# A change to a kernel

A Trainium2 kernel in raw Bass. Each change is traced through the code before it is run; then its result is given, and at the end why.

## The inputs

From the reference program:

~~~python
D_MODEL = 1024
BATCH = 1
SEQ = 512
DEPTH = 2
N_MIXERS = 2
HEAD_DIM = 64
ROPE_THETA = 10000.0
NORM_EPS = 1e-6
Q_BLOCK = 128
NSA_Q_HEADS = D_MODEL // HEAD_DIM
NSA_KV_HEADS = 4
NSA_GROUP = NSA_Q_HEADS // NSA_KV_HEADS
CMP_BLOCK = 32
CMP_STRIDE = 16
CMP_HIDDEN = 4 * HEAD_DIM
SEL_BLOCK = 64
SEL_TOPK = 8
SEL_Q_CHUNK = 32
NSA_WINDOW = 512
NSA_IN = NSA_Q_HEADS * HEAD_DIM + 6 * NSA_KV_HEADS * HEAD_DIM + 3 * NSA_Q_HEADS
SWA_Q_HEADS = D_MODEL // HEAD_DIM
SWA_KV_HEADS = 2
SWA_GROUP = SWA_Q_HEADS // SWA_KV_HEADS
SWA_WINDOW = 128
SWA_IN = SWA_Q_HEADS * HEAD_DIM + 2 * SWA_KV_HEADS * HEAD_DIM
MLP_HIDDEN = 4 * D_MODEL
DEPTH_2 = 1
N_MEM = 256
MIX_WIDTH = D_MODEL
POOL_WIDTH = MIX_WIDTH // 2
POOL_GROUPS = 4
POOL_GROUP_DIM = POOL_WIDTH // POOL_GROUPS
POOL_WINDOWS = (2, 4, 8, 16)
GLA_VALUE_WIDTH = MIX_WIDTH - POOL_WIDTH
GLA_KEY_WIDTH = GLA_VALUE_WIDTH // 2
GLA_HEADS = 4
GLA_DK = GLA_KEY_WIDTH // GLA_HEADS
GLA_DV = GLA_VALUE_WIDTH // GLA_HEADS
def setup_inputs(seed=0):
    out = dict(first_inputs(seed))
    for name, value in second_inputs(seed + 1).items():
        if name != "x":
            out[name + "_2"] = value
    return out
def setup_inputs(seed=0):
    import zlib
    import numpy as np
    out = dict(_drawn_inputs(seed))
    spreads = {}
    factors = {'nsa_phi_b1': 8.0,
     'nsa_phi_b2': 4.213,
     'swa_sinks': 4.701,
     'norm_mix_w_2': 2.809,
     'pool_scale_2': 6.114,
     'gk_b_2': 5.683,
     'gla_norm_w_2': 7.009,
     'norm_xattn_w_2': 8.0,
     'norm_mem_w_2': 8.0,
     'norm_ffn_w_2': 3.079,
     'ffn_conv_b_2': 26.8}
    for name, (base, spread) in spreads.items():
        noise = np.random.default_rng([zlib.crc32(name.encode()), seed]).standard_normal(out[name].shape)
        drawn = base * np.exp(spread * noise) if base else spread * noise
        out[name] = __import__('jax').numpy.asarray(drawn.astype(out[name].dtype))
    for name, factor in factors.items():
        out[name] = (out[name] * factor).astype(out[name].dtype)
    return out
~~~

## The kernel

This version passes the check below. Parts that the changes do not touch are left out, as marked.

~~~python
from contextlib import ExitStack
import concourse.bass as bass
import numpy as np
from concourse import mybir
F32 = mybir.dt.float32
F32R = mybir.dt.float32r
I32 = mybir.dt.int32
ALU = mybir.AluOpType
ACT = mybir.ActivationFunctionType
X = mybir.AxisListType.X
P = 128
D = 1024
S = 512
DC = D // P
# ... lines 15 to 19 left out
MEM = 256
MC = MEM // P
KB = 1024
NEG = -1.0e30
RING = 4
# ... lines 25 to 30 left out
UNITS_KV = 16
UNITS_Q = 8
# ... lines 33 to 35 left out
STAGES = (("nsa_in", UNITS_NSA_IN), ("phi", UNITS_PHI), ("nsa_out", UNITS_OUT), ("mlp0", UNITS_MLP),
          ("swa_in", UNITS_SWA_IN), ("swa_out", UNITS_OUT), ("mlp1", UNITS_MLP),
          ("mix_in", UNITS_MIX_IN), ("mix_out", UNITS_OUT), ("xq", UNITS_Q), ("kv", UNITS_KV),
          ("xo", UNITS_OUT), ("ffn", UNITS_FFN))
FIRST = {}
_n = 0
for _name, _count in STAGES:
    FIRST[_name] = _n
    _n += _count
UNITS = _n
SMALL = (("ones", P), ("ident", P), ("diag", P), ("prev", P), ("cmp_add", SC * P),
         ("inv", 1), ("cT", DC), ("ada_b", 96), ("norm_g", 64), ("pe", 32), ("b1", 4), ("b2k", 1), ("b2v", HD),
         ("w2", 4 * HD), ("sinks", HEADS), ("norm_mix", DC), ("norm_xattn", DC), ("norm_mem", DC),
         ("norm_ffn", DC), ("norm_final", DC), ("pool_scale", 4), ("gk_b", 2), ("gla_norm", 1),
         ("conv_w", 3 * 44), ("conv_b", 44), ("pool_w", 4 * P), ("gk_w2", 256), ("invcnt", 4 * 16),
         ("tri", HD), ("quarter", 4))
COL = {}
_n = 0
for _name, _count in SMALL:
    COL[_name] = (_n, _n + _count)
    _n += _count
SMALL_COLS = _n
BLOCKS = {"nsa": ((3, 0, 0), (2, 1, 0), (0, 1, 384), (1, 2, 0)), "swa": ((3, 0, 0), (2, 0, 256), (1, 1, 0), (0, 1, 256))}
TURNS = {"nsa": (((0, 0),), ((1, 0), (3, 384)), ((2, 0),)), "swa": (((2, 0), (3, 256)), ((0, 0), (1, 256)))}
COPIES = {"nsa": (("act", 512), ("dve", 512), ("dve", 256)), "swa": (("act", 384), ("dve", 512))}
ORDER = {"nsa": ((0, 0), (0, 1), (1, 0), (1, 1), ("cmp", 0), (0, 2), (0, 3), (1, 2), (1, 3)),
         "swa": ((0, 0), (0, 1), (0, 2), (0, 3))}
def place_of_units():
    n = {name: FIRST[name] for name, _ in STAGES}
    of = list(range(UNITS))
    def stage(name, runs):
        got = [n[name] + a + k for a, count in runs for k in range(count)]
        of[n[name]:n[name] + len(got)] = got
    stage("nsa_in", [(0, 4), (12, 4), (4, 2), (21, 1), (23, 1), (6, 2), (22, 1), (24, 1), (8, 2), (25, 1), (27, 1),
                     (10, 2), (26, 1), (28, 1), (16, 4), (20, 1)])
    stage("swa_in", ((8, 2), (0, 8), (10, 1)))
    stage("mix_in", ((0, 1), (4, 1), (7, 2), (5, 2), (12, 4), (3, 1), (2, 1), (1, 1), (9, 3), (16, 1)))
    for name in ("mlp0", "mlp1"):
# ... lines 74 to 84 stand in the diff
        self.blocks, self.turns, self.copies = BLOCKS[name], TURNS[name], COPIES[name]
        self.works = [(g, kind, j) for g in range(GROUPS) for kind, j in ORDER[name]]
        self.loads = 0 if before is None else GROUPS
        self.pairs = 0 if before is None else 2 * GROUPS
        self.nth0 = 0 if before is None else before.nth_end
        self.values0 = 0 if before is None else len(before.values)
        scores, exps, turned = (0, 0, 0) if before is None else before.ends
        copied = dict(act=0, dve=0) if before is None else dict(before.copied)
        self.t_bank = 3 if self.nsa else 4
        self.scored, self.expd, self.turn, self.copy = [], [], [], []
        self.s_free, self.t_free, self.nth = [], [], []
        last_s, last_t, n = {}, {}, self.nth0
        for w, (g, kind, j) in enumerate(self.works):
            cmp = kind == "cmp"
            banks = (1, 2) if cmp else sorted({self.s_bank(w, b) for _, b, _ in self.blocks})
            self.s_free.append({b: last_s.get(b) for b in banks})
            sc, ex = [], []
            for i, b, _ in ((None, 2, 0),) if cmp else self.blocks:
                scores += 1
                exps += 1
                sc.append(scores)
                ex.append(exps)
                for bank in banks if cmp else (self.s_bank(w, b),):
                    last_s[bank] = ("cmp", 2 * g + 2) if cmp else ("exp", exps)
            if not cmp and not self.nsa:
                exps += 1
                ex.append(exps)
            self.scored.append(sc)
            self.expd.append(ex)
            tb = (2,) if cmp else range(len(self.turns))
            self.t_free.append({b: last_t.get(b) for b in tb})
            tn, cp = {}, {}
            for b in tb:
                turned += 1
                tn[b] = turned
                engine = "act" if cmp else self.copies[b][0]
# ... lines 121 to 128 left out
        self.after, self.values = {}, []
# ... lines 130 to 172 left out
class Count:
# ... lines 174 to 185 left out
    def leave(self, turns):
        assert self.inner == self.per, f"{self.sem}: {self.inner} in a turn, not {self.per}"
# ... lines 188 to 200 left out
def build(nc, src, out):
    ctx = ExitStack()
    sb0 = (nc.sbuf_base + 63) // 64 * 64
    def at(name, kib, shape, dt=F32):
        return nc.alloc_sbuf_tensor_at(name, shape, dt, offset=sb0 + int(kib * KB))
# ... lines 206 to 209 left out
    ps = ctx.enter_context(nc.psum_tensor("ps", [P, 8, S], F32))
# ... lines 211 to 215 left out
    wh = at("wh", 80, [P, RING, DC, P], F32R)
    wl = at("wl", 96, [P, RING, DC, P], F32R)
# ... lines 218 to 232 left out
    w0 = k1 + 2.5
    assert w0 + 68 <= 207.75, w0
# ... lines 235 to 280 left out
    pr = at("pr", 48, [P, 3, 1280])
    pt = at("pt", w0 + 36, [P, 4, 1280])
    prc = at("prc", w0 + 56, [P, S])
    ptc = at("ptc", w0 + 58, [P, S])
    qscr = scratch("qscr", [HEADS, P, S])
    kscr = scratch("kscr", [2, GROUPS, 2, HD, S])
    cscr = scratch("cscr", [2, GROUPS, HD, S])
    kcscr = scratch("kcscr", [GROUPS, 2, P, 32])
    vcscr = scratch("vcscr", [GROUPS, 32, HD])
    trscr = scratch("trscr", [P, 2, S])
    po = at("po", 48, [P, 4, S])
    go = at("go", 56, [P, 4, S])
    mq = at("mq", w0, [P, 2, S])
    mk = at("mk", w0 + 4, [P, 2, S])
    mv = at("mv", w0 + 8, [P, SC, S])
    mr = at("mr", w0 + 16, [P, 4, S])
    lo_g = at("lo_g", w0 + 24, [16, S])
    gl = at("gl", w0 + 26, [P, 2, S])
    gl2 = at("gl2", w0 + 30, [P, 2, S])
    qd = at("qd", w0 + 34, [P, 2, S])
    kd = at("kd", w0 + 38, [P, 2, S])
    ke = at("ke", w0 + 42, [P, 2, S])
    ken = at("ken", w0 + 46, [P, SC, 2 * P])
    stt = at("stt", w0 + 50, [P, 8, 2, P])
    sct = at("sct", w0 + 58, [P, 2, 4, 2, HD])
    dec = at("dec", w0 + 62, [P, 2, 8])
    pd = at("pd", w0 + 62.5, [P, 2, S])
    pick = at("pick", w0 + 66.5, [P, 63])
    gend = at("gend", w0 + 66.75, [P, 2, 8])
    gsq = at("gsq", w0 + 26, [P, 4, S])
    oh = at("oh", w0, [P, DC, S], F32R)
    ol = at("ol", w0 + 38, [P, DC, S], F32R)
    me = at("me", 48, [P, DC, MEM])
    mh = at("mh", w0 + 16, [P, DC, MEM], F32R)
    ml = at("ml", w0 + 24, [P, DC, MEM], F32R)
    msq = at("msq", w0 + 54, [P, DC, MEM])
    xk = at("xk", w0, [P, DC, MEM])
    xv = at("xv", w0 + 8, [P, MC, D])
    xp = at("xp", w0 + 32, [P, 2, MEM])
    xs = at("xs", w0 + 34, [P, 16, 4])
    xq = at("xq", w0 + 38, [P, 4, S])
    xt = at("xt", w0 + 46, [P, 2, MC, S])
    xoh = at("xoh", w0 + 16, [P, DC, S], F32R)
    xol = at("xol", 48, [P, DC, S], F32R)
    uc = at("uc", 48, [P, 2, 2, S])
    ah_f = at("ah_f", 16, [P, DC, S])
    raw_in = [sem(f"raw_in{i}") for i in range(RING)]
    hi_done = sem("hi_done")
    lo_done = sem("lo_done")
    unit_used = sem("unit_used")
    evac = sem("evac")
    v_step = sem("v_step")
    a_step = sem("a_step")
    small_in = sem("small_in")
    x_in = sem("x_in")
    ada_in = [sem(f"ada_in{i}") for i in range(16)]
    first_in = sem("first_in")
    scale_part_made = sem("scale_part_made")
    scale_sum = sem("scale_sum")
    shift_made = sem("shift_made")
    cond_done = sem("cond_done")
    ada_first = sem("ada_first")
    adb_in = [sem(f"adb_in{i}") for i in range(2)]
    adb_used = sem("adb_used")
    adc_in = [sem(f"adc_in{i}") for i in range(RING)]
    adc_used = sem("adc_used")
    ada_sum = sem("ada_sum")
    setup_done = sem("setup_done")
    ang_done = sem("ang_done")
    trig_made = sem("trig_made")
    trig_kept = sem("trig_kept")
    trig_in = sem("trig_in")
    u_made = sem("u_made")
    x_new = sem("x_new")
    x_new_pool = sem("x_new_pool")
    sq_made = sem("sq_made")
    sq_added = sem("sq_added")
    sq_used = sem("sq_used")
    std_made = sem("std_made")
    inv_made = sem("inv_made")
    w_made = sem("w_made")
    z_made = sem("z_made")
# ... lines 363 to 462 left out
    NORMS = ("nsa_in", "mlp0", "swa_in", "mlp1", "mix_in", "mem", "xq", "ffn")
    SHARED = [name for name in NORMS if name not in ("nsa_in", "mem", "xq")]
# ... lines 465 to 507 left out
    def _(sp):
        early = slice(COL["inv"][0], COL["cT"][1])
        sp.dma_start(sm[:, early], src["small"][:, early]).then_inc(first_in, 16)
        sp.dma_start(pos_i[:], src["pos"]).then_inc(first_in, 16)
        def units(a, b):
            for u in range(a, b):
                if u >= RING:
                    sp.wait_ge(lo_done, u - (RING - 1))
# ... lines 516 to 566 left out
        for part in (slice(0, early.start), slice(early.stop, SMALL_COLS)):
# ... lines 568 to 594 left out
        for n in range(2):
            sp.wait_ge(evac, 2 + n + 1)
# ... lines 597 to 622 left out
        units(32, FIRST["nsa_out"] + RING)
# ... lines 624 to 638 left out
        for n in range(ADA_MLP):
            ada_load_mlp(n)
            u = FIRST["nsa_out"] + RING + n
            units(u, u + 1)
        units(FIRST["nsa_out"] + RING + ADA_MLP, FIRST["swa_in"] + RING)
        sp.wait_ge(t_made, 3 * DC)
        sp.dma_start(trig[:], trscr).then_inc(trig_in, 16)
        u = FIRST["swa_in"]
# ... lines 647 to 662 left out
        units(FIRST["swa_out"] + RING, FIRST["mix_out"] + 6)
        sp.wait_ge(pooled, 4)
        sp.dma_start(me[:], src["memT"]).then_inc(x_in, 16)
        units(FIRST["mix_out"] + 6, UNITS)
# ... lines 667 to 671 left out
    def _(pool):
        def low(u, slot):
            pool.wait_ge(hi_done, u + 1)
            nc.gpsimd.tensor_tensor(wl[:, slot], raw[:, slot], wh[:, slot].bitcast(F32), ALU.subtract).then_inc(lo_done, 1)
# ... lines 676 to 736 left out
        over_units(pool, 0, FIRST["nsa_out"] + RING, low)
        attention(PLAN_NSA)
        over_units(pool, FIRST["nsa_out"] + RING, FIRST["mlp0"] + RING, low)
        added_norm(0, "mlp0")
        over_units(pool, FIRST["mlp0"] + RING, FIRST["swa_in"] + RING, low)
        added_norm(1, "swa_in")
        over_units(pool, FIRST["swa_in"] + RING, FIRST["swa_in"] + RING + 9, low)
        attention(PLAN_SWA, early=True)
        over_units(pool, FIRST["swa_in"] + RING + 9, FIRST["swa_out"] + RING, low)
        attention(PLAN_SWA)
        over_units(pool, FIRST["swa_out"] + RING, FIRST["mlp1"] + RING, low)
        added_norm(2, "mlp1")
        over_units(pool, FIRST["mlp1"] + RING, FIRST["mix_in"] + RING, low)
        added_norm(3, "mix_in", shift=False)
        over_units(pool, FIRST["mix_in"] + RING, FIRST["ffn"] + RING, low)
        lows_of_norm("ffn")
        over_units(pool, FIRST["ffn"] + RING, UNITS, low)
    @block.tensor
    def _(pe):
        done = [0]
        def bank_free(n):
            if not isinstance(n, int) or n >= RING:
                pe.wait_ge(evac, n - (RING - 1))
        def products(out_ap, slot, high, low, k0=0, ks=DC, first=True, last=True, ready=None):
            for k in range(ks):
# ... lines 762 to 765 left out
                nc.tensor.matmul(out_ap, wh[:, slot, k], high[:, k0 + k], start=first and k == 0, stop=False)
                nc.tensor.matmul(out_ap, wl[:, slot, k], high[:, k0 + k], start=False, stop=False)
                mm = nc.tensor.matmul(out_ap, wh[:, slot, k], low[:, k0 + k], start=False, stop=last and k == ks - 1)
            return mm
        def products_t(bank, slot, high, low, tokens, ready=None):
            if ready is not None:
                pe.wait_ge(ready[0], ready[1] + DC)
            for i in range(tokens // P):
                o = ps[:, bank, i * P:(i + 1) * P]
                t = slice(i * P, (i + 1) * P)
                for k in range(DC):
                    nc.tensor.matmul(o, high[:, k, t], wh[:, slot, k], start=k == 0, stop=False)
                    nc.tensor.matmul(o, high[:, k, t], wl[:, slot, k], start=False, stop=False)
                    mm = nc.tensor.matmul(o, low[:, k, t], wh[:, slot, k], start=False, stop=k == DC - 1)
            return mm
        def gemm(first, count, high, low, turned=False, tokens=S, ks=DC, ready=None):
            n0 = done[0] - first
            def one(u, slot):
                n = u + n0
                bank = (slot + n0) % RING
                bank_free(n)
                pe.wait_ge(lo_done, u + 1)
                if turned:
                    mm = products_t(bank, slot, high, low, tokens, ready)
                else:
                    mm = products(ps[:, bank, 0:tokens], slot, high, low, ks=ks, ready=ready)
                mm.then_inc(unit_used, 1)
            over_units(pe, first, first + count, one)
            done[0] += count
        def gemm_pairs(first, pairs, high, low, tokens=S):
            for u in range(first, first + 2 * pairs, 2):
                n, slot = done[0], u % RING
                pe.wait_ge(lo_done, u + 2)
                for i in range(tokens // P):
                    if i % 2 == 0:
                        bank_free(n + i // 2)
                    o = ps[:, (n + i // 2) % RING, i % 2 * 256:i % 2 * 256 + 256].rearrange("p (a f) -> p a f", a=2)
                    t = slice(i * P, (i + 1) * P)
                    for k in range(DC):
                        nc.tensor.matmul(o, high[:, k, t], wh[:, slot:slot + 2, k], start=k == 0, stop=False)
                        nc.tensor.matmul(o, high[:, k, t], wl[:, slot:slot + 2, k], start=False, stop=False)
                        mm = nc.tensor.matmul(o, low[:, k, t], wh[:, slot:slot + 2, k], start=False, stop=k == DC - 1)
                mm.then_inc(unit_used, 2)
                done[0] += tokens // P // 2
        def gemm_first(first, high, low, ready):
            n = done[0]
            bank_free(n + 2)
            pe.wait_ge(lo_done, first + 3)
            for k in range(DC):
                pe.wait_ge(*ready[k])
                for j in range(3):
                    o, slot = ps[:, (n + j) % RING], (first + j) % RING
                    nc.tensor.matmul(o, wh[:, slot, k], high[:, k], start=k == 0, stop=False)
                    nc.tensor.matmul(o, wl[:, slot, k], high[:, k], start=False, stop=False)
                    mm = nc.tensor.matmul(o, wh[:, slot, k], low[:, k], start=False, stop=k == DC - 1)
                    if k == DC - 1:
                        mm.then_inc(unit_used, 1)
            done[0] += 3
# ... lines 824 to 827 left out
        def quarters(bank, squares_of, start, stop, tokens=S):
            for j in range(tokens // P):
# ... lines 830 to 832 left out
        def spread_out(bank, inverses, tokens=S):
            rows = tokens // 4
            for j in range(tokens // P):
# ... lines 836 to 839 left out
        def root_spread(slot, tokens=S, bank=5):
            roots[0] += 1
            pe.wait_ge(inv_made, roots[0])
            spread_out(bank, rs[:, slot], tokens).then_inc(spread, 1)
        def square_sum(c, tokens=S):
            q = squares[0]
            pe.wait_ge(sq_made, DC * q + c + 1)
            quarters(4, sq[:, c % 2], c == 0, c == DC - 1, tokens).then_inc(sq_used, 1)
# ... lines 848 to 852 left out
        def gemm_squared(first, high, low, ready=None, ks=DC, midway=None, adds=False, between=None):
            for c in range(DC):
                gemm(first + c, 1, high, low, ready=ready, ks=ks)
# ... lines 856 to 884 left out
        def attention(plan, early=None):
            if not early:
                pe.wait_ge(evac, done[0] if plan.nsa else done[0] - 1)
            works = plan.works
            def bank_read(of):
                if of is not None:
                    what, count = of
                    pe.wait_ge(cmp_read if what == "cmp" else p_made, count)
            def bank_copied(of):
                if of is not None:
                    engine, count = of
# ... lines 896 to 988 left out
            for t in range(0 if plan.nsa else EARLY, len(works) + LAG + 1):
# ... lines 990 to 1000 left out
                elif t == EARLY and not plan.nsa:
                    pe.wait_ge(evac, done[0])
# ... lines 1003 to 1012 left out
        def mlp(name, hid0):
            u = FIRST[name]
            for b, (what, grp) in enumerate(MLP_BLOCKS):
# ... lines 1016 to 1018 left out
                if what == "up":
                    if b == 0:
                        gemm_first(u, ah, al, A_READY[name])
                        gemm(u + 3, 1, ah, al)
                    else:
                        gemm(u, 4, ah, al)
                    sums()
                    gemm(u + 4, 4, ah, al)
                elif b == 7:
                    gemm_squared(u, hh, hl, ready=(hid_made, hid0 + 8 * grp), midway=sums, adds=True)
                else:
                    gemm(u, 4, hh, hl, ready=(hid_made, hid0 + 8 * grp))
                    sums()
                    gemm(u + 4, 4, hh, hl)
# ... lines 1033 to 1053 left out
        u = FIRST["nsa_in"]
        gemm_first(u, ah, al, A_READY["nsa_in"])
        gemm(u + 3, RING - 3, ah, al)
        gemm(u + RING, 4, ah, al)
        def compress(v, kind, half):
# ... lines 1059 to 1062 left out
            pe.wait_ge(lo_done, v + 2)
            for k in range(DC):
                high, low = xb_h[kind][:, DC * half + k], xb_l[kind][:, DC * half + k]
                nc.tensor.matmul(o, high, wh[:, slot:slot + 2, k], start=half == 0 and k == 0, stop=False)
                nc.tensor.matmul(o, high, wl[:, slot:slot + 2, k], start=False, stop=False)
                mm = nc.tensor.matmul(o, low, wh[:, slot:slot + 2, k], start=False, stop=half == 1 and k == DC - 1)
            mm.then_inc(unit_used, 2)
# ... lines 1070 to 1075 left out
        for p in range(4):
            gemm(u + 8 + 4 * p, 2, ah, al)
# ... lines 1078 to 1080 left out
        gemm_pairs(u + 24, 1, ah, al)
        turn_back(1)
        gemm_pairs(u + 26, 1, ah, al)
# ... lines 1084 to 1092 left out
        pe.wait_ge(lo_done, u + 29)
        products(ps[:, 7], (u + 28) % RING, ah, al).then_inc(unit_used, 1)
        attention(PLAN_NSA)
        gemm_squared(FIRST["nsa_out"], ah, al, ready=(o_split, 0), midway=lambda: ada_late(0), adds=True)
        mlp("mlp0", 0)
        gemm_first(FIRST["swa_in"], ah, al, A_READY["swa_in"])
        gemm(FIRST["swa_in"] + 3, 5, ah, al)
        attention(PLAN_SWA, early=True)
        gemm(FIRST["swa_in"] + 8, UNITS_SWA_IN - 8, ah, al)
        assert done[0] % RING == 3
        attention(PLAN_SWA)
        gemm_squared(FIRST["swa_out"], ah, al, ready=(o_split, 2 * GROUPS), adds=True)
        mlp("mlp1", 32)
        u = FIRST["mix_in"]
        gemm_first(u, ah, al, A_READY["mix_in"])
        pe.wait_ge(evac, done[0] - 2)
# ... lines 1109 to 1111 left out
        gemm(u + 3, 2, ah, al)
# ... lines 1113 to 1117 left out
        gemm(u + 5, 1, ah, al)
        gemm_pairs(u + 6, 1, ah, al)
        gemm_pairs(u + 8, 1, ah, al)
# ... lines 1121 to 1125 left out
        for n in range(8):
            for h in range(4):
                r, a = slice(64 * (h % 2), 64 * (h % 2) + 64), 64 * (n % 2)
# ... lines 1129 to 1132 left out
        pool_bank = {2: done[0] % RING}
        gemm(u + 10, 1, ah, al)
        pe.wait_ge(ken_made, 1)
        pe.wait_ge(sct_read, 1)
        for n in range(7):
            for h in range(4):
                t = slice(64 * (n % 2), 64 * (n % 2) + 64)
# ... lines 1140 to 1144 left out
        def head_out(h):
            r = slice(64 * (h % 2), 64 * (h % 2) + 64)
            for n in range(8):
                t, col = slice(64 * (n % 2), 64 * (n % 2) + 64), h % 2 * 256 + n // 2 * 64
# ... lines 1149 to 1153 left out
        pool_bank[1] = done[0] % RING
        gemm(u + 11, 1, ah, al)
        pe.wait_ge(states, 1)
        head_out(0)
        head_out(1).then_inc(gla_out, 1)
        pool_mix(2, pool_bank[2])
        pool_bank[0] = done[0] % RING
        gemm(u + 12, 1, ah, al)
        pe.wait_ge(gla_o, 2)
        head_out(2)
        head_out(3).then_inc(gla_out, 1)
        pool_mix(1, pool_bank[1])
        gemm(u + 13, 1, ah, al)
        pool_mix(0, pool_bank[0])
        pe.wait_ge(gla_sq, 4)
        for h in range(4):
            for j in range(SC):
                mm = nc.tensor.matmul(ps[32 * j:32 * j + 32, 4, 0:P], pick[:, 31 - h:63 - h], gsq[:, h, j * P:(j + 1) * P],
                                      start=h == 0, stop=h == 3)
        mm.then_inc(gla_ss, 1)
        gemm(u + 14, 1, ah, al)
        pe.wait_ge(gla_inv, 1)
        for h in range(4):
            for j in range(SC):
                at_row = small("ident")[:, 32 * j + h:32 * j + h + 1].to_broadcast([P, P])
                mm = nc.tensor.matmul(ps[:, 4 + h, j * P:(j + 1) * P], at_row, rs[:, 0, 0:P], start=True, stop=True)
            mm.then_inc(gla_spread, 1)
        gemm(u + 15, 2, ah, al)
        pe.wait_ge(evac, done[0] - 4)
        def memory(c):
            if c == 2:
                pe.wait_ge(mem_sq, DC)
                for k in range(DC):
                    mm = quarters(6, msq[:, k], k == 0, k == DC - 1, MEM)
                mm.then_inc(mem_sum, 1)
            if c == 4:
                root_spread(0, MEM, bank=7)
            if c >= DC - 1:
# ... lines 1192 to 1199 stand in the diff
            for i in (2 * pair, 2 * pair + 1):
                w = SC * h + i
                if w >= 2:
                    pe.wait_ge(xp_made, w - 1)
                for c in range(2):
                    mm = nc.tensor.matmul(ps[:, 4 + w % 2, 0:MEM], xq[:, 2 * (h % 2) + c, i * P:(i + 1) * P], xk[:, 2 * h + c],
                                          start=c == 0, stop=c == 1)
                mm.then_inc(xs_made, 1)
        def xturn(h, pair):
            if pair:
                pe.wait_ge(xt_made, 2 * h + 1)
            elif h:
                pe.wait_ge(xo_split, 2 * h)
            for i in range(2):
                w = SC * h + 2 * pair + i
                pe.wait_ge(xp_normed, w + 1)
                for m in range(MC):
                    mm = nc.tensor.transpose(ps[:, 6, i * MEM + m * P:i * MEM + (m + 1) * P], xp[:, w % 2, m * P:(m + 1) * P],
                                             small("ident"))
# ... lines 1219 to 1224 stand in the diff
                for m in range(MC):
# ... lines 1226 to 1239 stand in the diff
            xvalues(h)
        gemm_squared(FIRST["xo"], xoh, xol, ready=(xo_split, 0))
        u = FIRST["ffn"]
        made = 0
        for what, grp in FFN_BLOCKS:
            n = FF_GROUPS[grp]
            if what == "up":
                if grp == 0:
                    gemm_first(u, ah, al, A_READY["ffn"])
                    gemm(u + 3, 2 * n - 3, ah, al)
                else:
                    gemm(u, 2 * n, ah, al)
                u += 2 * n
            else:
                ready = (hid_made, 64 + sum(FF_GROUPS[:grp]))
                if grp == 2:
                    gemm_squared(u, hh, hl, ks=n, ready=ready)
                else:
                    gemm(u, 8, hh, hl, ks=n, ready=ready)
                u += 8
    @block.vector
    def _(dve):
        v = nc.vector
        chain = Count(v_step)
        banks = [0]
        units = [0]
        normed = [0]
        stds = [0]
        sets = [1]
        added = [0]
        def mark(ins):
            ins.then_inc(v_step, 1)
            return chain.add()
        def link(ins):
            dve.wait_ge(v_step, mark(ins))
        def rms(slot, tokens=S):
            stds[0] += 1
            dve.wait_ge(std_made, stds[0])
            inv = rs[0:tokens // 4, slot, 0:P]
            v.reciprocal(inv, inv).then_inc(inv_made, 1)
        def spread_rs(tokens=S, bank=5):
            dve.wait_ge(spread, stds[0])
            return ps[:, bank, 0:tokens]
# ... lines 1283 to 1400 left out
        def bank():
# ... lines 1402 to 1404 left out
            dve.wait_ge(unit_used, units[0])
            return ps[:, b]
        def pair_banks(tokens=S):
            units[0] += 2
            dve.wait_ge(unit_used, units[0])
            for _ in range(tokens // P // 2):
                banks[0] += 1
                yield ps[:, (banks[0] - 1) % RING]
        def banks_loop(count, one, steps=0):
            with dve.Fori(0, count // RING) as it:
                chain.enter(it, steps)
                for j in range(RING):
                    dve.wait_ge(unit_used, it * RING + (units[0] + j + 1))
# ... lines 1418 to 1498 left out
        def rotary(to, whole=False, query=False):
# ... lines 1500 to 1507 left out
            v.tensor_tensor(to[:, 3], a, sin, ALU.mult).then_inc(evac, 1)
            v.tensor_tensor(to[:, 1], b, sin, ALU.mult)
            v.tensor_tensor(to[:, 2], b, cos, ALU.mult).then_inc(evac, 1)
            dve.wait_ge(evac, banks[0])
# ... lines 1512 to 1644 left out
        def squared_out(one, meanwhile=None, factor=None):
# ... lines 1646 to 1659 left out
            for c in range(DC):
# ... lines 1661 to 1663 left out
                one(c).then_inc(evac, 1)
                if factor:
                    dve.wait_ge(evac, banks[0])
# ... lines 1667 to 1695 left out
        def mlp(layer):
            hid = [32 * layer]
            for b, (what, grp) in enumerate(MLP_BLOCKS):
                def up(c):
# ... lines 1700 to 1704 left out
                    v.scalar_tensor_tensor(out=t, in0=b, scalar=0.0, in1=rs[:, k % 2], op0=ALU.max,
                                           op1=ALU.mult).then_inc(evac, 1)
# ... lines 1707 to 1709 left out
                def down(c):
                    if grp == 0:
                        v.tensor_copy(y[:, c], bank()).then_inc(evac, 1)
                    else:
                        v.tensor_tensor(y[:, c], bank(), y[:, c], ALU.add).then_inc(evac, 1)
# ... lines 1715 to 1729 left out
        for n in range(2):
            v.tensor_copy(vtmp[:, n], bank()).then_inc(evac, 1)
        def compressed(kind):
            dve.wait_ge(unit_used, units[0])
# ... lines 1734 to 1740 left out
        def branch_values(branch):
            for half, b in enumerate(pair_banks()):
                op = v.tensor_copy(vv[:, branch, 2 * half:2 * half + 2], b.rearrange("p (i f) -> p i f", i=2))
                op.then_inc(evac, 1)
# ... lines 1745 to 1773 left out
        dve.wait_ge(unit_used, units[0])
# ... lines 1775 to 1793 left out
        v.tensor_copy(v_t[:], bank()).then_inc(evac, 1)
# ... lines 1795 to 1799 left out
        def out_bank(o, rows=P, cols=S, scale=None):
            b = bank()[0:rows, 0:cols]
            (v.tensor_copy(o, b) if scale is None else v.tensor_scalar(o, b, scale, None, ALU.mult)).then_inc(evac, 1)
# ... lines 1803 to 1835 left out
        def values(c):
            for half, b in enumerate(pair_banks()):
                v.tensor_copy(mv[:, 2 * half:2 * half + 2, c * 256:(c + 1) * 256],
                              b.rearrange("p (i f) -> p i f", i=2)).then_inc(evac, 1)
# ... lines 1840 to 1898 left out
        pool_low(2, pb[2]).then_inc(evac, 1)
# ... lines 1900 to 1902 left out
        pool(0)
        heads_out(1)
        pool_low(1, pb[1]).then_inc(evac, 1)
        pool_low(0, pb[0]).then_inc(evac, 1)
        dve.wait_ge(gla_std, 1)
        v.reciprocal(rs[:, 0, 0:P], rs[:, 0, 0:P]).then_inc(gla_inv, 1)
        for h in range(4):
            dve.wait_ge(gla_spread, h + 1)
            op = v.scalar_tensor_tensor(out=go[:, h], in0=go[:, h], scalar=small("gla_norm"), in1=ps[:, 4 + h],
                                        op0=ALU.mult, op1=ALU.mult)
        link(op)
        def head_low(h):
            dve.wait_ge(head_high, h + 1)
            v.tensor_tensor(ol[:, 4 + h], go[:, h], oh[:, 4 + h].bitcast(F32), ALU.subtract).then_inc(evac, 1)
        for h in range(4):
            dve.wait_ge(silu_made, h + 1)
            v.tensor_tensor(go[:, h], go[:, h], mr[:, h], ALU.mult).then_inc(head_made, 1)
            if h:
                head_low(h - 1)
        head_low(3)
        banks[0] += 4
        units[0] += 4
        def add_out(meanwhile=None):
            squared_out(lambda c: v.tensor_tensor(x[:, c], bank(), x[:, c], ALU.add), meanwhile)
        def memory(c):
            if c == 3:
                rms(0, MEM)
            if 4 <= c < 7:
                if c == 4:
                    dve.wait_ge(spread, stds[0])
                for k in MEM_CHUNKS[c]:
                    v.scalar_tensor_tensor(out=me[:, k], in0=me[:, k], scalar=small("norm_mem")[:, k:k + 1],
                                           in1=ps[:, 7, 0:MEM], op0=ALU.mult, op1=ALU.mult).then_inc(t_made, 1)
                for k in MEM_CHUNKS[c]:
                    dve.wait_ge(high_made, DC * normed[0] + k + 1)
                    v.tensor_tensor(ml[:, k], me[:, k], mh[:, k].bitcast(F32), ALU.subtract).then_inc(a_ready, 1)
# ... lines 1939 to 1953 stand in the diff
            dve.wait_ge(xs_made, w + 1)
            link(v.tensor_reduce(xs[:, w, 0:1], ps[:, 4 + w % 2, 0:MEM], X, ALU.max))
            v.tensor_scalar(xs[:, w, 1:2], xs[:, w, 0:1], -(256 ** -0.5), None, ALU.mult).then_inc(xn_made, 1)
        def xnorm(w):
            dve.wait_ge(xp_made, w + 1)
            link(v.reciprocal(xs[:, w, 3:4], xs[:, w, 2:3]))
            v.tensor_scalar(xp[:, w % 2], xp[:, w % 2], xs[:, w, 3:4], None, ALU.mult).then_inc(xp_normed, 1)
        def xsplit(h):
            for e in range(2):
                dve.wait_ge(xo_high, 2 * h + e + 1)
                v.tensor_tensor(xol[:, 2 * h + e], ps[:, 7 - e], xoh[:, 2 * h + e].bitcast(F32),
                                ALU.subtract).then_inc(xo_split, 1)
        xmax(0)
        xmax(1)
        for h in range(4):
            xnorm(4 * h)
            xnorm(4 * h + 1)
            if h < 3:
                out_bank(xq[:, 2 * ((h + 1) % 2)])
            xmax(4 * h + 2)
            xmax(4 * h + 3)
            xnorm(4 * h + 2)
            xnorm(4 * h + 3)
            if h < 3:
# ... lines 1978 to 1983 stand in the diff
        def taps(o, bk, c):
            cw = small("conv_w").rearrange("p (k c) -> p k c", k=3)
            link(v.tensor_scalar(o, bk, cw[:, 2, c], small("conv_b")[:, c], ALU.mult, ALU.add))
            link(v.scalar_tensor_tensor(out=o[:, 1:S], in0=bk[:, 0:S - 1], scalar=cw[:, 1, c], in1=o[:, 1:S],
                                        op0=ALU.mult, op1=ALU.add))
            v.scalar_tensor_tensor(out=o[:, 2:S], in0=bk[:, 0:S - 2], scalar=cw[:, 0, c], in1=o[:, 2:S],
                                   op0=ALU.mult, op1=ALU.add).then_inc(evac, 1)
        c0 = 0
        for what, grp in FFN_BLOCKS:
            if what == "up":
                n = FF_GROUPS[grp]
                turns = n // 2
                with dve.Fori(0, turns) as it:
                    chain.enter(it, 12)
                    for j in range(RING):
                        dve.wait_ge(unit_used, it * RING + (units[0] + j + 1))
                        c = it * 2 + (c0 + j // 2)
                        o = uc[:, j // 2, j % 2]
                        taps(o, ps[:, (banks[0] + j) % RING], bass.ds(c + FF_CHUNKS * (j % 2), 1))
                        if j % 2:
                            dve.wait_ge(conv_silu, it * 2 + (c0 + j // 2 + 1))
                            dve.wait_ge(evac, it * RING + (banks[0] + j + 1))
                            k = it * 2 + j // 2
                            link(v.tensor_tensor(uc[:, j // 2, 1], uc[:, j // 2, 0], uc[:, j // 2, 1], ALU.mult))
                            hid_h = hh[:, bass.ds(k, 1)]
                            link(v.tensor_copy(hid_h, uc[:, j // 2, 1:2]))
                            v.tensor_tensor(hl[:, bass.ds(k, 1)], uc[:, j // 2, 1:2], hid_h.bitcast(F32),
                                            ALU.subtract).then_inc(hid_made, 1)
                    chain.leave(turns)
                banks[0] += 2 * n
                units[0] += 2 * n
                c0 += n
            else:
                def down(i, j, bk):
                    b4 = (banks[0] + j) % RING
                    xc = x[:, bass.ds(i, 1)]
                    v.tensor_tensor(xc, ps[:, b4:b4 + 1], xc, ALU.add).then_inc(evac, 1)
# ... lines 2021 to 2030 left out
    def _(act):
# ... lines 2032 to 2041 left out
        def highs(first, last):
            def high(u, slot):
                act.wait_ge(raw_in[slot], (u // RING + 1) * 16 if isinstance(u, int) else (u - slot) * 4 + 16)
                if not isinstance(u, int) or u >= RING:
                    act.wait_ge(unit_used, u - (RING - 1))
                a.copy(wh[:, slot], raw[:, slot]).then_inc(hi_done, 1)
            over_units(act, first, min(last, UNITS), high)
# ... lines 2049 to 2055 left out
        def root(slot, tokens=S):
            act.wait_ge(sq_used, squared[0])
            rows = tokens // 4
# ... lines 2059 to 2064 left out
        def highs_and_squares(u, out_t, bank0, factor=None, beside=None):
            for c in range(DC):
                if c < DC - 1:
                    highs(u + RING + c, u + RING + c + 1)
                else:
                    a.activation(warm[:], eps[:], ACT.Sqrt)
                act.wait_ge(evac, bank0 + c + 1)
# ... lines 2072 to 2083 left out
            highs(u + RING + DC - 1, u + RING + DC)
# ... lines 2085 to 2108 left out
        highs(0, RING)
# ... lines 2110 to 2126 left out
        highs(4, 10)
        rotated(0, pair)
        highs(10, 11)
        token_highs(0, 0)
        highs(11, 12)
        rotated(1, pair)
        highs(12, 13)
        token_highs(0, 1)
        highs(13, 14)
        rotated(2, pair, query=True)
        highs(14, 16)
        token_highs(1, 0)
        highs(16, 20)
        rotated(3, pair, query=True)
        token_highs(1, 1)
        highs(20, 22)
        rotated(4, pair, query=True)
        highs(22, 26)
        rotated(5, pair, query=True)
        highs(26, 28)
# ... lines 2147 to 2149 left out
        highs(28, 33)
# ... lines 2151 to 2205 left out
        def mlp(name, b0, hid0):
            u = FIRST[name]
            hid = hid0
            for b, (what, grp) in enumerate(MLP_BLOCKS):
                if what == "up":
                    for c in range(DC):
                        highs(u + RING + c, u + RING + c + 1)
                        act.wait_ge(evac, b0 + 8 * b + c + 1)
                        a.copy(hh[:, c], ps[:, 5 + 2 * (hid % 2)]).then_inc(hid_high, 1)
                        hid += 1
                elif b < 7:
                    highs(u + RING, u + DC + RING)
# ... lines 2218 to 2221 left out
        u = FIRST["nsa_out"]
# ... lines 2223 to 2229 left out
        u = FIRST["swa_in"]
        highs(u + RING, u + RING + 2)
        rotated(6, pair_s)
        for p in range(4):
            highs(u + RING + 2 + 2 * p, u + RING + 4 + 2 * p)
# ... lines 2235 to 2237 left out
        highs(u + RING + 10, u + RING + 11)
        n += UNITS_SWA_IN
        attention(PLAN_SWA)
        u = FIRST["swa_out"]
# ... lines 2242 to 2247 left out
        def used(first, last):
            highs(FIRST["mix_in"] + first + RING, FIRST["mix_in"] + last + 1 + RING)
# ... lines 2250 to 2257 left out
        def head_silu(h):
            act.wait_ge(unit_used, FIRST["mix_in"] + 14 + h)
# ... lines 2260 to 2305 left out
        def memory(c):
# ... lines 2307 to 2313 left out
            if 4 <= c < 7:
                for k in MEM_CHUNKS[c]:
                    act.wait_ge(t_made, DC * normed[0] + k + 1)
                    a.copy(mh[:, k], me[:, k]).then_inc(high_made, 1)
        highs_and_squares(FIRST["mix_out"], x, n, beside=memory)
        normed[0] += 1
        n += 8
        highs(KV0 + RING, KV0 + RING + 2)
        for c in range(DC):
            act.wait_ge(t_made, DC * normed[0] + c + 1)
            a.copy(ah[:, c], tt[:, c % 3]).then_inc(high_made, 1)
            highs(KV0 + RING + 2 + c, KV0 + RING + 3 + c)
        normed[0] += 1
        highs(KV0 + RING + 10, XQ0 + RING + 2)
        n += UNITS_Q + UNITS_KV - 4
        def xexp(w):
            act.wait_ge(xn_made, w + 1)
            if w >= 2:
                act.wait_ge(xp_turned, w - 1)
            a.activation(xp[:, w % 2], ps[:, 4 + w % 2, 0:MEM], ACT.Exp, bias=xs[:, w, 1:2], scale=256 ** -0.5,
                         accum_out=xs[:, w, 2:3]).then_inc(xp_made, 1)
        def xcopy(h, pair):
            act.wait_ge(xp_turned, 4 * h + 2 * pair + 2)
            if pair == 0 and h >= 2:
                act.wait_ge(xo_made, 2 * (h - 1))
            a.copy(xt[:, h % 2, :, 2 * pair * P:(2 * pair + 2) * P].rearrange("p m (i q) -> p m i q", i=2),
                   ps[:, 6].rearrange("p (i m q) -> p m i q", i=2, m=MC)).then_inc(xt_made, 1)
        xexp(0)
        xexp(1)
        for h in range(4):
            xcopy(h, 0)
            if h < 3:
                highs(XQ0 + RING + 2 * h + 2, XQ0 + RING + 2 * h + 3)
            xexp(4 * h + 2)
            xexp(4 * h + 3)
            xcopy(h, 1)
            if h < 3:
                highs(XQ0 + RING + 2 * h + 3, XQ0 + RING + 2 * h + 4)
                xexp(4 * h + 4)
                xexp(4 * h + 5)
# ... lines 2354 to 2359 stand in the diff
        u = FIRST["ffn"]
        c0 = 0
        for what, grp in FFN_BLOCKS:
            if what == "down":
                if grp == 2:
                    highs_and_squares(u, x, n)
                else:
                    highs(u + RING, u + 8 + RING)
                u += 8
                n += 8
                continue
            size = FF_GROUPS[grp]
            for c in range(size):
                highs(u + RING + 2 * c, u + RING + 2 * c + 2)
                act.wait_ge(evac, n + 2 * c + 1)
                o = uc[:, c % 2, 0]
                a.activation(o, o, ACT.Silu).then_inc(conv_silu, 1)
            u += 2 * size
            n += 2 * size
    ctx.close()
def unit_tiles(w, order=None):
    rows, cols = w.shape
    w = np.pad(w, ((0, -rows % D), (0, -cols % P)))
    t = w.reshape(w.shape[0] // D, DC, P, w.shape[1] // P, P).transpose(3, 0, 2, 1, 4)
    return t.reshape(t.shape[0], t.shape[1], P, D)
def halves(w, heads):
    t = w.reshape(w.shape[0], heads // 4, 4, 2, 32).transpose(0, 1, 3, 2, 4)
    return t.reshape(w.shape[0], heads * HD)
def flat(t):
    return t.reshape(-1, P, D)
def mlp_units(up, down):
    a, b = unit_tiles(up), unit_tiles(down)
    parts = []
    for what, g in (("u", 0), ("u", 1), ("d", 0), ("u", 2), ("d", 1), ("u", 3), ("d", 2), ("d", 3)):
        parts.append(flat(a[8 * g:8 * g + 8] if what == "u" else b[:, g:g + 1]))
    return parts
def by_chunk(v):
    return np.ascontiguousarray(np.asarray(v).reshape(-1, P).T)
def lay_out(i):
# ... lines 2399 to 2416 left out
    kv = flat(unit_tiles(i["xattn_wkv_2"][0]))
    units.append(np.concatenate([kv[:7], kv[8:], kv[7:8]]))
# ... lines 2419 to 2425 left out
    assert units.shape[0] == UNITS, units.shape
# ... lines 2427 to 2451 left out
    assert table.shape == (P, SMALL_COLS)
    ada = i["ada_w"].reshape(2, DC, P, 6, D).transpose(0, 3, 1, 2, 4).reshape(96, P, D)
    xt = i["x"][0].T.reshape(DC, P, S).transpose(1, 0, 2)
    mem = i["mem_2"][0].T.reshape(DC, P, MEM).transpose(1, 0, 2)
    return dict(units=units, small=table, ada=ada, xT=xt, memT=mem,
# ... lines 2457 to 2472 left out
~~~

## The check

Each version is built for the chip and then run in the instruction-level simulator with its race detector on. The run must end, and the outputs must be finite and agree with the reference within bounds. A version can fail by a data race, a semaphore race, a deadlock, NaN or inf, wrong values, a read of memory that it has not written, or a refusal by the build. The simulator fills memory that was never written with NaN and refuses most reads of bytes that still belong to an earlier tile.

## Change 1, to the kernel above

~~~diff
--- before.py
+++ after.py
@@ -74,11 +74,13 @@
         stage(name, [(8 * b, 8) for b in (0, 2, 1, 4, 3, 6, 5, 7)])
     stage("ffn", ((0, 16), (32, 8), (16, 16), (52, 8), (40, 12), (60, 8)))
     xattn = n["xq"]
-    of[xattn:xattn + UNITS_KV + UNITS_Q] = [*range(n["kv"], n["kv"] + UNITS_KV), *range(n["xq"], n["xq"] + UNITS_Q)]
+    kv = n["kv"]
+    of[xattn:xattn + UNITS_KV + UNITS_Q] = [*range(kv, kv + 13), kv + 15, *range(n["xq"], n["xq"] + UNITS_Q), kv + 14, kv + 13]
     assert sorted(of) == list(range(UNITS))
     return of
 PLACE = place_of_units()
-KV0, XQ0 = FIRST["xq"], FIRST["xq"] + UNITS_KV
+KV0, XQ0 = FIRST["xq"], FIRST["xq"] + UNITS_KV - 2
+LAST_VALUES = XQ0 + UNITS_Q
 class Plan:
     def __init__(self, name, before=None):
         self.name, self.nsa = name, name == "nsa"
@@ -1192,8 +1194,8 @@
                 gemm(KV0 + c - DC + 1, 1, mh, ml, tokens=MEM, ready=A_READY["mem"])
         gemm_squared(FIRST["mix_out"], oh, ol, ready=(evac, done[0] - 8), between=memory)
         gemm(KV0 + 2, 5, mh, ml, tokens=MEM)
-        gemm_pairs(KV0 + 7, 4, mh, ml, tokens=MEM)
-        gemm(KV0 + 15, 1, mh, ml, tokens=MEM)
+        gemm_pairs(KV0 + 7, 3, mh, ml, tokens=MEM)
+        gemm(KV0 + 13, 1, mh, ml, tokens=MEM)
         gemm(XQ0, 2, ah, al, ready=A_READY["xq"])
         def xscores(h, pair):
             pe.wait_ge(evac, done[0])
@@ -1219,6 +1221,8 @@
                 mm.then_inc(xp_turned, 1)
         def xvalues(h):
             pe.wait_ge(xt_made, 2 * h + 2)
+            if h == 3:
+                pe.wait_ge(evac, done[0])
             if h:
                 pe.wait_ge(xo_split, 2 * h - 1)
             for e in range(2):
@@ -1226,14 +1230,32 @@
                     mm = nc.tensor.matmul(ps[:, 7 - e], xv[:, m, (2 * h + e) * P:(2 * h + e + 1) * P],
                                           xt[:, h % 2, m], start=m == 0, stop=m == MC - 1)
                 mm.then_inc(xo_made, 1)
+        def last_values(i):
+            assert LAST_VALUES % RING == 3
+            n, t = done[0], slice(i * P, (i + 1) * P)
+            if i == 0:
+                pe.wait_ge(lo_done, LAST_VALUES + 2)
+                bank_free(n)
+            o = ps[:, n % RING, i * 256:i * 256 + 256].rearrange("p (a f) -> p a f", a=2)
+            for k in range(DC):
+                nc.tensor.matmul(o, mh[:, k, t], wh[:, 0:4:3, k], start=k == 0, stop=False)
+                nc.tensor.matmul(o, mh[:, k, t], wl[:, 0:4:3, k], start=False, stop=False)
+                mm = nc.tensor.matmul(o, ml[:, k, t], wh[:, 0:4:3, k], start=False, stop=k == DC - 1)
+            if i:
+                mm.then_inc(unit_used, 2)
+                done[0] += 1
         xscores(0, 0)
         for h in range(4):
             if h < 3:
                 gemm(XQ0 + 2 * h + 2, 1, ah, al)
+            else:
+                last_values(0)
             xturn(h, 0)
             xscores(h, 1)
             if h < 3:
                 gemm(XQ0 + 2 * h + 3, 1, ah, al)
+            else:
+                last_values(1)
             xturn(h, 1)
             if h < 3:
                 xscores(h + 1, 0)
@@ -1939,15 +1961,14 @@
         add_out(memory)
         normed[0] += 1
         def memory_out(i):
-            if 7 <= i < 11:
-                c = i - 7
+            if 7 <= i < 10 or i == 11:
+                c = min(i - 7, 3)
                 for b in pair_banks(MEM):
                     v.tensor_copy(xv[:, :, c * 256:(c + 1) * 256], b.rearrange("p (i f) -> p i f", i=MC)).then_inc(evac, 1)
             else:
                 out_bank(xk[:, min(i, 7)], cols=MEM)
         norm("xq", x, small_at("norm_xattn"), None, ah, al, beside=memory_out)
         memory_out(10)
-        memory_out(11)
         out_bank(xq[:, 0])
         out_bank(xq[:, 1])
         def xmax(w):
@@ -1978,6 +1999,8 @@
                 out_bank(xq[:, 2 * ((h + 1) % 2) + 1])
                 xmax(4 * h + 4)
                 xmax(4 * h + 5)
+            else:
+                memory_out(11)
             xsplit(h)
         add_out()
         norm_shared("ffn", small_at("norm_ffn"), None)
@@ -2354,6 +2377,7 @@
             for e in range(2):
                 act.wait_ge(xo_made, 2 * h + e + 1)
                 a.copy(xoh[:, 2 * h + e], ps[:, 7 - e]).then_inc(xo_high, 1)
+        highs(LAST_VALUES + RING, LAST_VALUES + RING + 2)
         highs_and_squares(FIRST["xo"], x, n)
         n += UNITS_OUT
         highs_of_norm(ah, n=n)
~~~

### Trace

1. Hunks in order.
 - `of[xattn:...]`, `XQ0`, `LAST_VALUES`: order of the 24 cross-attention units; ring slots follow.
 - Tensor, `gemm_pairs(KV0 + 7, 3, ...)`, `gemm(KV0 + 13, 1, ...)`: one pair fewer early; banks 0 to 3, `unit_used`, `evac`.
 - `xvalues`: an `evac` wait for `h == 3`.
 - `last_values`: reads `mh`, `ml`, `wh`/`wl` slots 0 and 3, writes one bank; called twice at `h == 3`.
 - Vector, `memory_out`: indices 10 and 11 change meaning; 11 moves to `h == 3` and writes `xv` columns 768 to 1023.
 - Scalar: `highs(LAST_VALUES + RING, LAST_VALUES + RING + 2)` added.

2. Unit order. `lay_out` stores K0 to K6, V0 to V7, K7, so kv+7..kv+14 are V0..V7 and kv+15 is K7. The new list loads K0..K6 and V0..V5 (13 units), then K7, eight xq units, V7 and V6. Length is 13+1+8+2 = 24 and each appears once, so `assert sorted(of)` holds. The tensor queue uses KV0+0 and +1 in `memory`, +2..+6, pairs (7,8), (9,10), (11,12), then +13 = K7, then XQ0 = KV0+14. These agree.

3. Does `assert LAST_VALUES % RING == 3` hold? The nsa_in runs sum to 29, covering nsa_in and phi (run starts reach 28, and `highs(28, 33)` matches nsa_out at 29). Then mlp0 is at 37, swa_in 101, swa_out 112, mlp1 120, mix_in 184, mix_out 201, xq 209. LAST_VALUES = 209 + 22 = 231, and 231 mod 4 = 3. It holds. Unit 231 (V7) sits in slot 3 and 232 (V6) in slot 0. `wh[:, 0:4:3, k]` takes slots 0 and 3, so V6 fills columns 0..127 and V7 columns 128..255, the order `xv[:, :, 768:1024]` needs. Steps are along the free dimension (3072 elements), the output is 2 x 256 fp32 = 2 KiB, one bank.

4. Are the high parts made in time, with no cycle? Scalar covers KV0+4, +5, then +6..+13, then `highs(KV0 + RING + 10, XQ0 + RING + 2)` = KV0+14..KV0+19; the last waits `unit_used` >= XQ0+2, which `gemm(XQ0, 2)` gives. In the head loop h=0 makes XQ0+6, +7; h=1 makes 231 and 232; h=2 makes 233 and 234 (xo+0, xo+1), the last waiting `unit_used` >= XQ0+8, met by the h=2 gemms. The added call makes 235 and 236, waiting 232 and 233, which `mm.then_inc(unit_used, 2)` in `last_values(1)` supplies. Slots 3 and 0 cannot be replaced before then. `highs_and_squares(FIRST["xo"], ...)` continues at 237. No gap and no cycle here.

5. Bank counts. Let b be `done[0]` when KV0 is issued, leaving its mix_out interleaving aside. Keys 0..6 take 7, three pairs take 3, K7 takes 1, xq takes 8: `last_values` uses n = b+19. Vector: `memory_out` 0..6 keys, 7..9 pairs, 10 gives `xk[:, min(10, 7)]`, then eight `out_bank` for xq, then `memory_out(11)` with c = min(4, 3) = 3. Both sides reach b+20. `pair_banks(MEM)` waits units +2, which only `last_values(1)` posts, after both halves. The wait `pe.wait_ge(evac, done[0])` in `xvalues(3)` orders the `xv` write before its read. Vector reaches `memory_out(11)` after `xnorm(15)`; the tensor queue can run `last_values(1)` before that. Closed.

6. Are `mh` and `ml` still intact at h=3? The old code's last read of them was before `gemm(XQ0, ...)`. The addresses are `mh = at("mh", w0 + 16, [P, DC, MEM])`: 8 x 256 x 4 = 8192 bytes, w0+16..w0+24; `ml` is w0+24..w0+32. Also `xoh = at("xoh", w0 + 16, [P, DC, S])`: 16 KiB, w0+16..w0+32, 2 KiB a chunk. `xoh` covers exactly `mh` and `ml`, and the diff moves neither.

7. Who writes `xoh`, and when? Scalar: `act.wait_ge(xo_made, 2 * h + e + 1)` then `a.copy(xoh[:, 2 * h + e], ps[:, 7 - e])`, per head. Head 0 writes w0+16..20 (`mh` chunks 0..3), head 1 w0+20..24 (`mh` chunks 4..7), head 2 w0+24..28 (`ml` chunks 0..3). All three precede head 3 in the scalar queue. So `last_values` reads attention outputs in place of all of `mh`. V6 and V7 for head 3 would be wrong on any schedule.

8. Are the writes at least ordered with the reads? Heads 0 and 1: `xturn(2, 0)` waits `xo_split` >= 4, and each split waits `xo_high`, so those copies precede. Head 2: the tensor queue issues `xturn(2,1)`, `xscores(3,0)`, `xvalues(2)`, then at once `last_values(0)`. `xvalues(2)` posts `xo_made` 5 and 6, which release the copies into `xoh[:, 4]` and `xoh[:, 5]`. What could hold `last_values(0)` behind them?
 - `pe.wait_ge(lo_done, 233)`: needs `hi_done` 233, from the h=1 highs; earlier than the head 2 copies.
 - `bank_free(b + 19)`: `evac` >= b+16, an xq bank from an earlier head.
 - `xscores(3, 0)`: `evac` >= b+19, posted by vector's second h=2 `out_bank`, before `xsplit(2)`; `xp_made` >= 12, from `xexp(11)`, before the copies.
 - `xvalues(2)`: `xo_split` >= 3 and `xt_made` >= 6, both earlier.
 None follows `xo_high` 5. The first wait that does is `xo_split` >= 6 in `xturn(3, 0)`, issued after `last_values(0)`.

9. Thus scalar writes w0+24..w0+28 while the tensor engine reads `ml[:, 0..3, 0:128]` from those bytes, with no semaphore between them. The Trainium skill's architecture overview says that engines run in parallel and synchronise only through semaphores, and calls unsynchronised access to the same memory a real hazard. The missing order exists on every schedule. `last_values(1)` comes after `xturn(3, 0)`, so it is ordered but still reads overwritten data.

10. Remaining places. PSUM: n mod 4 is in 0..3, away from banks 4..7. The two halves share a bank: half 1 starts after half 0 has finished its sums and uses disjoint columns, so clearing the written bits loses nothing. The strided operand leaves slots 1 and 2 alone, where units 233 and 234 may be arriving.

11. Weighing. The unit order, counts, banks and waits balance, so no build refusal or hang appears. Two faults share one cause, the aliasing of `xoh` with `mh`/`ml`. The unordered head 2 copy against `last_values(0)` is met during the run by the race detector; the wrong V6 and V7 would appear only when outputs are compared. The overwritten bytes are finite and written, so NaN is not expected. The forecast is a data race, with wrong values behind it.

Verdict before the run: it fails with a data race (chance of passing: 3 in 100).

### Result

The version read memory that it had not written, or went out of bounds.

~~~text
RuntimeError: Attempt to read data for sbuf tensor mh_140 (id: 97) accessed memory that's potentially conflicting with
  - xoh_149 (line 207, 
~~~

## Trying a fix

Steps 6 and 7 found this fault: the message's `mh_140` is the tensor read by `last_values`, and `xoh_149` is the one whose head outputs take over its bytes at w0+16. The message is cut after "line 207". `xoh` needs 16 KiB outside `mh`/`ml`.

~~~diff
--- before.py
+++ after.py
@@ -321,7 +321,7 @@
     xp = at("xp", w0 + 32, [P, 2, MEM])
     xs = at("xs", w0 + 34, [P, 16, 4])
-    xq = at("xq", w0 + 38, [P, 4, S])
-    xt = at("xt", w0 + 46, [P, 2, MC, S])
-    xoh = at("xoh", w0 + 16, [P, DC, S], F32R)
+    xq = at("xq", w0 + 36, [P, 4, S])
+    xt = at("xt", w0 + 44, [P, 2, MC, S])
+    xoh = at("xoh", w0 + 52, [P, DC, S], F32R)
     xol = at("xol", 48, [P, DC, S], F32R)
     uc = at("uc", 48, [P, 2, 2, S])
~~~

`xq` fills w0+36 to 44, `xt` 44 to 52 and `xoh` 52 to 68, exactly the asserted end. `xs` ends at w0+34.25. Of the printed tensors, those under the new ranges, `msq`, `pick` and `ol` among them, have had their last reads before the new writes. The risk is a live tensor in left-out lines, likely `sq` if it lay above w0, or a hidden slip around slots 0 and 3. A pass is likely. Chance of passing: 82 in 100.

The patched version passed the check.

The run confirms that with `xoh` off `mh` and `ml` the moved V6 and V7 products agree with the reference, without race or hang; the patched version was not run on a chip. The patch cures the fault and keeps the change and its overlap. Its cost is room: `xoh` ends exactly at w0+68 and now also covers `pick` and `gend`, whose later use would meet this fault. The forecast's `sq` risk guessed at left-out lines.

## Why change 1 failed

The deciding rule is the check's own: it refuses most reads of bytes that now belong to another tensor, the matmul operand's here among them. Before the change, the last read of `mh` came before any head's output existed, so the tensor queue's order and the scalar engine's `xo_made` wait before each copy kept the overlap with `xoh` harmless. The first product of `last_values(0)`, `mh[:, k, t]` with k = 0, is likely the refused read.

A chip would be harmed too (not run): by the code's addresses, V6 and V7 would be computed from attention outputs.

The trace in hindsight. Steps 6 and 7 reached the cause. Step 11 went wrong: "The unordered head 2 copy against `last_values(0)` is met during the run by the race detector; the wrong V6 and V7 would appear only when outputs are compared." It treated "finite and written" as enough, though step 7 had shown all of `mh` replaced, and this check refuses such a read.

Within `last_values(0)` the order was printed. The first matmul reads `mh[:, k, t]`, whose overwriting is ordered and certain; `ml[:, k, t]` comes only third. So the ownership fault comes ahead of the race of steps 8 and 9. That race follows from the printed waits, but no run shows it. The patched version does not have it, since `xoh` no longer touches `ml`. The recounted unit, bank and semaphore numbers hold.

To carry over. When work is moved later past writes to an overlapping `at(...)` buffer, compare the address ranges. If a finished write has already taken the bytes, this check refuses most reads of the old name, a plain matmul operand's among them, so rank that ahead of a race on a later matmul's operand.
